# A change to a kernel

A Trainium2 kernel in Tile. Each change is traced through the code before it is run; then its result is given, and at the end why.

## The inputs

From the reference program:

~~~python
D_MODEL = 1024
BATCH = 1
SEQ = 256
DEPTH = 2
HEAD_DIM = 64
A_HEADS = 8
A_KV_HEADS = 2
A_GROUP = A_HEADS // A_KV_HEADS
A_WINDOW = 128
A_BLOCK = 128
A_BAND_BLOCKS = 3
B_HEADS = 8
GRID_W = 64
B_MAX_ROWS = 8
B_WIN_C = 16
B_QBLOCK_C = 16
B_KBAND_C = 32
FFN_HIDDEN = -(-8 * D_MODEL // (3 * 256)) * 256
ROPE_THETA = 10000.0
EPS = 1e-6
NEG = -1e30
A_Q_W = A_HEADS * HEAD_DIM
A_KV_W = A_KV_HEADS * HEAD_DIM
B_W = B_HEADS * HEAD_DIM
IN_WIDTHS = [A_Q_W, A_KV_W, A_KV_W, B_W, B_W, B_W, D_MODEL, D_MODEL]
IN_COLS = sum(IN_WIDTHS)
IN_SPLITS = np.cumsum(IN_WIDTHS)[:-1].tolist()
N_HEADS_A = 8
HEAD_DIM_A = 64
D_A = N_HEADS_A * HEAD_DIM_A
ATTN_PATTERNS = ((128, 1), (512, 4), (2048, 16))
ATTN_BLOCK = 128
NUM_BUCKETS = 32
MAX_DISTANCE = 2048
N_HEADS_M = 4
HEAD_DIM_M = 128
D_M = N_HEADS_M * HEAD_DIM_M
CONV_K = 4
MLSTM_CHUNK = 128
P_IN = 3 * D_A + 2 * D_M
D_FF = 2816
N_EXPERTS = 8
TOP_K = 2
D_FF_E = 3584
N_DENSE = (DEPTH + 1) // 2
N_MOE = DEPTH // 2
def setup_inputs(seed=0):
    out = dict(first_inputs(seed))
    for name, value in second_inputs(seed + 1).items():
        if name != "x":
            out[name + "_2"] = value
    return out
def setup_inputs(seed=0):
    import zlib
    import numpy as np
    out = dict(_drawn_inputs(seed))
    spreads = {}
    factors = {'attn_norm_g': 7.415,
     'q_norm_a': 8.0,
     'k_norm_a': 8.0,
     'sink_a': 8.0,
     'q_norm_b': 8.0,
     'k_norm_b': 8.0,
     'rel_bias_b': 2.836,
     'rel_bias_2': 3.507,
     'b_gate_2': 8.0,
     'conv_b_2': 8.0,
     'm_norm_g_2': 25.453,
     'router_b_2': 8.0}
    for name, (base, spread) in spreads.items():
        noise = np.random.default_rng([zlib.crc32(name.encode()), seed]).standard_normal(out[name].shape)
        drawn = base * np.exp(spread * noise) if base else spread * noise
        out[name] = __import__('jax').numpy.asarray(drawn.astype(out[name].dtype))
    for name, factor in factors.items():
        out[name] = (out[name] * factor).astype(out[name].dtype)
    return out
~~~

## The kernel

This version passes the check below. Parts that the changes do not touch are left out, as marked.

~~~python
import contextlib
import math
import numpy as np
import concourse.bass as bass
import concourse.tile as tile
from concourse import mybir
F32 = mybir.dt.float32
F32R = mybir.dt.float32r
I32 = mybir.dt.int32
BF16 = mybir.dt.bfloat16
AF = mybir.ActivationFunctionType
ALU = mybir.AluOpType
AX = mybir.AxisListType
S, D, NL, FF, FE, NE = 256, 1024, 2, 2816, 3584, 8
NEG = -1e30
ALPHA = (2.0 * NL) ** 0.25
TWO_PI = 2.0 * math.pi
MAGIC = 12582912.0
_BUFS = {
    "raw": 4, "wh": 5, "wl": 5, "s2": 24, "bc": 2, "tiny": 40, "mm": 4, "ax": 4,
    "taps": 2, "wif": 2, "bif": 2, "stats": 2, "rms": 4,
}
# ... lines 23 to 38 stand in the diff
    _at += _n * _many
_WIDE = 8192
_COLS = {}
def _constants():
    p = np.arange(128)
    cols, early = {}, {}
    cols["ident"] = np.eye(128)
    early["inv"] = np.tile((10000.0 ** (-np.arange(32, dtype=np.float64) / 32))[None, :], (128, 1))
    key = np.arange(S)[None, :]
    far = np.where(np.abs(key[:, :128] + 128 - p[:, None]) <= 128, 0.0, NEG)
    early["mask"] = np.concatenate([far.T, np.zeros((128, 128)), far], axis=1)
    low = p[None, :] <= p[:, None]
# ... lines 51 to 61 stand in the diff
        for k, v in group.items():
            _COLS[k] = (at, at + v.shape[1], where)
            at += v.shape[1]
        got.append(np.concatenate(list(group.values()), axis=1).astype(np.float32))
    return got
_CST, _EARLY = _constants()
def _multiplicity():
    p = np.arange(128)[:, None]
    dist = np.concatenate([p - np.arange(128)[None, :], p + 128 - np.arange(256)[None, :]], axis=1)
    c = (
        ((dist >= 0) & (dist <= 128)).astype(int)
# ... lines 73 to 75 left out
    return np.where(c > 0, np.log(np.maximum(c, 1)), NEG).astype(np.float32)
class _Nothing:
    shape = (128, 1)
    def __getattr__(self, name):
        return self
    def __call__(self, *a, **k):
        return self
    def __getitem__(self, i):
        return self
    def __enter__(self):
        return self
    def __exit__(self, *a):
        return None
    def __gt__(self, o):
        return self
class Weights:
    def __init__(self):
        self.pieces, self.parts = [], []
        self.size = {}
    def add(self, blocks, w, e):
        name = "wpre" if e is None else "wexp"
        per, sub = 2048 // w, 1024 // w
        for i in range(0, len(blocks), per):
            part = blocks[i : i + per]
            n = len(part)
            key = (name, e)
            at = self.size.get(key, 0)
            self.size[key] = at + 128 * n * w
            for j in range(0, n, sub):
                self.parts.append((len(self.pieces), j, min(sub, n - j)))
            self.pieces.append((name, e, at, n, w, part))
class Stream:
    def __init__(self, k, order, e=None):
        self.k, self.order, self.e = k, order, e
        self.used = self.split = self.loaded = self.over = 0
        self.raw, self.ready = {}, {}
        self.to_pool = 0
        self.done, self.held, self.lead = -1, True, _AHEAD
        self.slots, last, used = [], {}, {}
        ring, cycles = [], [["raw"] * _BUFS["raw"]]
        wide = e is None
        for i, piece in enumerate(order.pieces):
            if wide and piece[0] == "wexp":
                ring, wide, cycles = [], False, _CYCLES[:]
# ... lines 120 to 128 left out
            self.slots.append((a, last.get(slot, -1)))
            last[slot] = i
    def room(self, a, n, w):
        k = self.k
        if a == "raw":
            return [k.tl(k.ring, "raw", [128, n, w])], n
        if a == "bc":
            return [k.row(1024).rearrange("p (n w) -> p n w", w=w) for _ in range(2)], 1024 // w
        if a == "xT":
            raw = k.tl(k.keep, "xTl", [128, 8, S], F32R).bitcast(F32)
# ... lines 139 to 141 left out
        at = 2048 * int(a)
        return [k.wide[:, at : at + n * w].rearrange("p (n w) -> p n w", w=w)], n
    def load(self, upto):
        k = self.k
        while self.loaded < len(self.order.pieces) and (self.loaded < upto if upto else self.slots[self.loaded][1] <= self.done):
            if self.held and self.slots[self.loaded][0] in ("bc", "xT"):
                return
            name, e, at, n, w, _ = self.order.pieces[self.loaded]
            size = 128 * n * w
            a = self.slots[self.loaded][0]
# ... lines 152 to 158 stand in the diff
                step = per if 0 < self.loaded < len(self.order.pieces) - 1 else 1024 // w
                for j in range(0, per, step):
                    k.nc.sync.dma_start(raw[:, j : j + step], src[:, per * i + j : per * i + j + step])
            self.raw[self.loaded] = tiles, per
            self.loaded += 1
    def ahead(self, upto):
        k = self.k
        nc = k.nc
        parts = self.order.parts
        while self.split < min(upto, len(parts)):
            p, j, m = parts[self.split]
            self.load(p + 1)
            (tiles, per), w = self.raw[p], self.order.pieces[p][4]
            wh = k.tl(k.ring, "wh", [128, m, w], F32R)
            wl = k.tl(k.ring, "wl", [128, m, w], F32R)
# ... lines 174 to 176 left out
            for i in range(0, m, step):
                h, l = wh[:, i : i + step], wl[:, i : i + step]
                raw = tiles[(j + i) // per][:, (j + i) % per : (j + i) % per + step]
                nc.scalar.copy(h, raw)
                engine.tensor_tensor(l, raw, h.bitcast(F32), op=ALU.subtract)
            self.ready[self.split] = [(wh[:, i], wl[:, i]) for i in range(m)]
            self.split += 1
            if self.split == len(parts) or parts[self.split][0] != p:
# ... lines 185 to 187 left out
    def next(self):
        self.used += 1
        self.ahead(max(self.used, min(self.used + self.lead, self.over + _BUFS["wh"])))
        return self.ready.pop(self.used - 1)
    def release(self):
        self.over += 1
        self.ahead(min(self.used + self.lead, self.over + _BUFS["wh"]))
class Transposed:
    def __init__(self, k, make):
        self.k, self.make = k, make
        self.tiles = None
        self.gens, self.r, self.rh = {}, [None, None], [None, None]
    def parts(self):
        if self.tiles is None:
            k = self.k
            self.tiles = [k.tl(k.keep, tag, [128, 8, S], F32R) for tag in ("xTh", "xTl")]
        return self.tiles
    def feed(self, t, n):
        self.gens[t, n] = None
        self.gens[t, n] = self.k.go(self.make(t, n, self))
    def cut(self, t, n, src):
        hi, lo = (a[:, 4 * n : 4 * n + 4, 128 * t : 128 * t + 128] for a in self.parts())
        self.k.split_T(lambda i: src[:, 128 * i : 128 * i + 128], 4, hi, lo)
    def all(self):
        self.k.finish(*self.gens.values())
    def __call__(self, t, k):
        self.k.finish(self.gens[t, k // 4])
        hi, lo = self.parts()
        return hi[:, k, 128 * t : 128 * t + 128], lo[:, k, 128 * t : 128 * t + 128]
class Kernel:
    def __init__(self, tc, io, upto="all", orders=None):
        self.tc, self.nc, self.io = tc, tc.nc, io
        self.upto = upto
        self.dry = orders is None
        self.orders = [Weights(), Weights()] if orders is None else orders
        self.order = self.orders[0]
        self.stream = None if self.dry else Stream(self, self.order)
# ... lines 225 to 230 stand in the diff
            return _Nothing()
        return pool.tile(list(shape), dt, tag=tag, name=f"{tag}_{self.uid}", bufs=_BUFS.get(tag, 1))
    def s2(self, *shape, dt=F32):
        return self.tl(self.work, "s2", [128, *shape], dt)
    def row(self, *shape):
        return self.tl(self.work, "bc", [128, *shape])
    def tiny(self, *shape):
        return self.tl(self.small, "tiny", [128, *shape])
    def ax(self, *shape):
        return self.tl(self.psum, "ax", [128, *shape])
    def mm(self, *shape):
        return self.tl(self.psum, "mm", [128, *shape])
    def c(self, name):
        a, b, early = _COLS[name]
        return self.early[:, a:b] if early else self.cst[:, a:b]
    def w(self, name, i=0):
        at, n = _ROOM[name]
        return self.wide[:, at + n * i : at + n * i + n]
    def bcast_row(self, dst, src, queue=None):
        (queue or self.nc.gpsimd).dma_start(dst, src.partition_broadcast(128))
    def go(self, gen):
        self.side.append(gen)
        self.step(gen)
        return gen
# ... lines 255 to 263 left out
    def wait(self, name):
        for _ in range(_WAIT[name]):
            yield
    def until(self, *gens):
        while any(g in self.side for g in gens):
            yield
    def finish(self, *gens):
        for g in gens:
            while g in self.side:
                self.tick()
    def begin(self, blocks, w=512, e=None):
        if self.dry:
            self.order.add(blocks, w, e)
    def parts(self, n, w=512):
        sub = 1024 // w
        for j in range(0, n, sub):
            m = min(sub, n - j)
            yield j, ([(_Nothing(), _Nothing())] * m if self.dry else self.stream.next())
    def used(self):
        if not self.dry:
            self.stream.release()
    def mac(self, out, x, w, first, last):
        nc = self.nc
        (xh, xl), (wh, wl) = x, w
        nc.tensor.matmul(out, xh, wh, start=first, stop=False)
        nc.tensor.matmul(out, xh, wl, start=False, stop=False)
        nc.tensor.matmul(out, xl, wh, start=False, stop=last)
    def project(self, lhs, nk, cols, done, k0=0, w=512, outer=0):
        self.begin([(128 * (k0 + k), cols) for k in range(nk)], w)
        sub = 1024 // w
        out = [None, None]
        def part(t, j, blocks):
            if out[t] is None:
                out[t] = self.mm(w)
            for i, b in enumerate(blocks):
                k = j + i
                self.mac(out[t], lhs(t, k), b, k == 0, k == nk - 1)
            if j + len(blocks) == nk:
                done(t, out[t])
            self.tick()
        it = list(range(0, nk, sub))
        inner = len(it) - outer
        gen = self.parts(nk, w)
# ... lines 307 to 311 left out
        rest = []
        for j, blocks in gen:
            part(0, j, blocks)
            rest.append((j, blocks))
        for j, blocks in rest:
            part(1, j, blocks)
            self.used()
    def project_T(self, xT, arr, l, c0, done):
        nc = self.nc
        self.begin([(128 * k, [(arr, (l,), c0, 512)]) for k in range(8)])
        out = [self.mm(2, S) for _ in range(2)]
        xT.all()
        hi, lo = xT.parts()
        for j, blocks in self.parts(8):
            for c in range(4):
                o = out[c // 2][:, c % 2]
                z = slice(128 * c, 128 * c + 128)
                for i, (wh, wl) in enumerate(blocks):
                    k = j + i
                    kw = dict(skip_group_check=True)
                    nc.tensor.matmul(o, wh[:, z], hi[:, k], start=k == 0 and c % 2 == 0, stop=False, **kw)
                    nc.tensor.matmul(o, wh[:, z], lo[:, k], start=False, stop=False, **kw)
                    nc.tensor.matmul(o, wl[:, z], hi[:, k], start=False, stop=k == 7, **kw)
# ... lines 335 to 339 left out
    def evac(self, dst, src):
        nc = self.nc
        self.ev += 1
        if self.ev % 2:
            nc.scalar.copy(dst, src)
        else:
            nc.vector.tensor_copy(dst, src)
    def rstd(self, ss, shape, scale, eps):
        nc = self.nc
        r = self.tiny(*shape)
        nc.gpsimd.tensor_scalar(r, ss, scale, eps, op0=ALU.mult, op1=ALU.add)
# ... lines 351 to 361 stand in the diff
        else:
            nc.scalar.activation(hi, ps, AF.Copy, scale=scale)
            nc.vector.scalar_tensor_tensor(lo, ps, scale, hi.bitcast(F32), op0=ALU.mult, op1=ALU.subtract)
    def to_T(self, src, n, dst):
        nc = self.nc
        ps = self.ax(n, 128)
        for i in range(n):
            nc.tensor.transpose(ps[:, i], src(i), self.c("ident"))
        self.evac(dst, ps)
    def plain(self, t, n, xT):
        z = slice(512 * n, 512 * n + 512)
        yield from self.wait("p")
        xT.cut(t, n, self.x[t][:, z])
    def scaled(self, g, name="x"):
        ss = [self.tiny(2) for _ in range(2)]
        def f(t, n, xT):
# ... lines 378 to 381 left out
            junk = self.w("junk").bitcast(BF16)
            nc.scalar.activation(junk, self.x[t][:, z], AF.Square, accum_out=ss[t][:, n : n + 1])
            if n:
                s = ss[t]
                r = self.tl(self.small, "rms", [128, 2])
# ... lines 387 to 391 left out
            yield from self.wait(name)
            xT.cut(t, n, xg)
        return f
    def normed(self, g, b, routed=False):
        st = [self.tiny(2, 6) for _ in range(2)]
        def f(t, n, xT):
# ... lines 398 to 401 left out
            if n == 0:
                yield from self.until_set(xT.gens, (t, 1))
                yield from self.until(xT.gens[t, 1])
                return
            mv = self.tiny(2)
            V.bn_aggr(mv, st[t])
            r = self.rstd(mv[:, 1:2], (1,), 1.0, 1e-5)
            if t == 0 and not self.dry:
                self.stream.to_pool = _POOL
            Z = [slice(512 * i, 512 * i + 512) for i in range(2)]
            for z in Z:
                V.scalar_tensor_tensor(x[:, z], x[:, z], mv[:, 0:1], g[:, z], op0=ALU.subtract, op1=ALU.mult)
            for z in Z:
                V.scalar_tensor_tensor(x[:, z], x[:, z], r, b[:, z], op0=ALU.mult, op1=ALU.add)
            for i in range(2):
                yield from self.wait("n1" if i else "n0")
# ... lines 418 to 423 left out
    def until_set(self, d, key):
        while key not in d:
            yield
    def rope_tables(self):
        nc = self.nc
        pos = self.tiny(2)
        V = nc.gpsimd
# ... lines 431 to 438 left out
        V.tensor_scalar(n, n, MAGIC, None, op0=ALU.subtract)
        V.tensor_scalar(nh, n, 1.0 / 4096, MAGIC, op0=ALU.mult, op1=ALU.add)
        V.tensor_scalar(nh, nh, MAGIC, 4096.0, op0=ALU.subtract, op1=ALU.mult)
        V.tensor_tensor(nl, n, nh, op=ALU.subtract)
        rest, parts = TWO_PI, []
# ... lines 444 to 453 left out
        V.tensor_scalar(n, n, MAGIC, None, op0=ALU.subtract)
        for v in parts:
            less(n, v)
        yield from self.wait("t")
# ... lines 458 to 469 left out
        V = self.nc.vector
# ... lines 471 to 484 left out
        nc.scalar.activation(q, v, AF.Square, scale=scale)
        nc.vector.reduce_sum(ss, q, axis=AX.X)
        r = self.rstd(ss, (nh,), 1.0 / 64, 1e-6)
        nc.gpsimd.tensor_scalar(r, r, scale, None, op0=ALU.mult)
# ... lines 489 to 494 left out
        V = self.nc.vector
# ... lines 496 to 504 left out
        V.tensor_tensor(out, qn, sw, op=ALU.add)
    def softmax_pair(self, t, h0, q, k, v, bias, nk, sink, o):
        nc = self.nc
        V = nc.vector
        nt = nk // 128
        ps = self.ax(2, nk)
# ... lines 511 to 514 left out
        yield from self.wait("s0")
# ... lines 516 to 524 left out
        yield from self.wait("s1")
# ... lines 526 to 533 left out
        yield from self.wait("s2")
# ... lines 535 to 539 left out
        yield from self.wait("s3")
# ... lines 541 to 545 left out
    def attention(self, name, deps, q, k, v, bias, nk, sink, y, beside=None):
        yield from self.until(*deps())
        yield from self.wait(name)
        jobs = [(t, h0) for t in range(2) for h0 in (0, 1, 4, 5)]
        live = []
# ... lines 551 to 571 left out
    def heads_out(self, o, y, t):
        y[t] = None
        yield from self.wait("o")
        hi, lo = self.s2(4, 128, dt=F32R), self.s2(4, 128, dt=F32R)
# ... lines 576 to 578 left out
    def ffn(self, xT, gate_up, down, first, nxt):
        nc = self.nc
        (ga, gi, g0), (ua, ui, u0) = gate_up
# ... lines 582 to 585 left out
        for seg in (6, 5):
            uT = {}
            def hidden(j, t, ps):
                u = self.s2(2, 256)
                if xT.r[t] is None:
                    nc.scalar.activation(u[:, 0], ps[:, 0:256], AF.Silu)
                    nc.vector.tensor_tensor(u[:, 1], ps[:, 256:512], u[:, 0], op=ALU.mult)
                else:
                    nc.scalar.activation(u[:, 0], ps[:, 0:256], AF.Silu, scale=xT.r[t])
                    nc.vector.scalar_tensor_tensor(u[:, 1], ps[:, 256:512], xT.r[t], u[:, 0], op0=ALU.mult, op1=ALU.mult)
                yield from self.wait("u")
                d = self.s2(4, 128, dt=F32R)
                self.split_T(lambda i: u[:, 1, 128 * i : 128 * i + 128], 2, d[:, 0:2], d[:, 2:4])
                uT[j, t] = d
            gens = {}
            def start(j):
                return lambda t, ps: gens.__setitem__((j, t), self.go(hidden(j, t, ps)))
            for j in range(done, done + seg):
                cols = [(ga, gi, g0 + 256 * j, 256), (ua, ui, u0 + 256 * j, 256)]
# ... lines 605 to 610 left out
            last = done + seg == nj
# ... lines 612 to 622 left out
    def branches(self, G, which, l):
        V = self.nc.vector
        for br, (wait, y, arr, side) in enumerate(which):
            def lhs(t, k):
                self.finish(wait)
# ... lines 628 to 637 left out
    def mix(self, G, t, n):
        yield from self.wait("mix")
        hi, lo = self.s2(4, 128, dt=F32R), self.s2(4, 128, dt=F32R)
        self.split_T(lambda i: G[t][:, 512 * n + 128 * i : 512 * n + 128 * i + 128], 4, hi, lo, scale=0.5)
        self.mixed_T[t, n] = hi, lo
    def mixed_lhs(self, t, k):
        self.finish(self.mixed[t, k // 4])
        hi, lo = self.mixed_T[t, k // 4]
# ... lines 646 to 650 left out
    def first_block(self, l, xT, nxt, heads):
        nc = self.nc
        V = nc.vector
# ... lines 654 to 656 left out
        bias = self.w("bias")
        nc.gpsimd.dma_start(bias, io["bias_b"][l])
        bias = bias.rearrange("p (a b) -> p a b", a=8)
# ... lines 660 to 662 left out
        G = [self.tl(self.keep, f"gate{t}", [128, 2 * D]) for t in range(2)]
# ... lines 664 to 668 left out
        def prep_q(t, ps):
# ... lines 670 to 677 left out
            yield from self.wait("q")
# ... lines 679 to 682 left out
        def prep_k(t, ps):
# ... lines 684 to 689 left out
            yield from self.wait("k")
# ... lines 691 to 697 left out
        self.project(xT, 8, W(1792, 512), keep_v, outer=4)
# ... lines 699 to 701 left out
        self.project(xT, 8, W(512, 256), later(prep_k), w=256)
# ... lines 703 to 712 left out
        def prep_b(dst, gain):
            def f(t, ps):
                qn = yield from self.head_norm(ps, 8, xT.r[t])
                V.tensor_tensor(qn, qn, gain[:, None].to_broadcast([128, 8, 64]), op=ALU.mult)
                yield from self.wait("b")
# ... lines 718 to 739 left out
        xT = Transposed(self, self.scaled(g))
# ... lines 741 to 749 left out
        V = nc.vector
        e, z, q, p = [self.tiny(*shape) for _ in range(4)]
        V.tensor_scalar(e, f, -1.0, None, op0=ALU.mult)
        V.tensor_tensor(e, e, f, op=ALU.min)
        nc.scalar.activation(e, e, AF.Exp)
        yield
        V.tensor_scalar(z, e, 2.0, None, op0=ALU.add)
        V.reciprocal(z, z)
        V.tensor_tensor(z, z, e, op=ALU.mult)
        V.tensor_tensor(q, z, z, op=ALU.mult)
# ... lines 760 to 765 left out
        V.tensor_tensor(p, p, z, op=ALU.mult)
        V.tensor_scalar(e, f, 0.0, None, op0=ALU.min)
        V.tensor_tensor(e, e, p, op=ALU.subtract)
        yield
        return e
    def conv(self, ps, taps, h, xx, wait):
        nc = self.nc
        V = nc.vector
# ... lines 774 to 779 left out
        nc.scalar.activation(th, a, AF.Tanh, scale=0.5)
        yield
        V.scalar_tensor_tensor(a, th, 1.0, a, op0=ALU.add, op1=ALU.mult)
        xx[h] = d
    def mlstm(self, l, deps, xx, thz, mg, bif, wif, out):
        nc = self.nc
        V, T = nc.vector, nc.tensor
# ... lines 787 to 793 left out
        yield from self.wait("m0")
        xms, xcs = [xx[h][:, 0] for h in range(4)], [xx[h][:, 1] for h in range(4)]
        qk, vT = [], []
        for h in range(4):
# ... lines 798 to 803 left out
            yield from self.wait("m1")
        for h0 in range(0, 4, 2):
# ... lines 806 to 810 left out
            yield from self.wait("m2")
        psg = self.ax(2, 8)
        for t in range(2):
            z = slice(128 * t, 128 * t + 128)
            for i in range(12):
                src = (qk[i % 4][:, 0], qk[i % 4][:, 1], vT[i % 4])[i // 4]
# ... lines 817 to 820 left out
        yield from self.wait("m3")
        vv = self.w("v129").rearrange("p (n h d) -> p n h d", n=4, h=4)
        vx = []
        for t in range(2):
# ... lines 825 to 831 left out
            yield from self.wait("m4")
        ps = self.ax(4, 128)
# ... lines 834 to 836 left out
        nc.scalar.activation(kt, ps, AF.Copy, scale=sc)
        lf = yield from self.log_sigmoid(gf, (2, 4))
        yield from self.wait("m15")
        ps = self.ax(3, 4)
# ... lines 841 to 847 left out
        yield from self.wait("m5")
        C, ends = None, []
        for t in range(2):
# ... lines 851 to 861 left out
            yield from self.wait("m6")
# ... lines 863 to 865 left out
            yield from self.wait("m7")
# ... lines 867 to 880 left out
            yield from self.wait("m8")
            V.scalar_tensor_tensor(W, pss, sc, A, op0=ALU.mult, op1=ALU.mult)
            yield from self.wait("m9")
# ... lines 884 to 889 left out
            yield from self.wait("m10")
            if t == 0:
                V.tensor_tensor(kt, kt, A[:, :, 127:128].to_broadcast([128, 4, 128]), op=ALU.mult)
                yield from self.wait("m11")
# ... lines 894 to 899 left out
            else:
                for h0 in range(0, 4, 2):
# ... lines 902 to 906 left out
                    yield from self.wait("m12")
            ends.append(self.go(self.mlstm_out(t, num, em, thz[t], mg, out)))
        yield from self.until(*ends)
    def mlstm_out(self, t, num, em, thz, mg, out):
        nc = self.nc
        V = nc.vector
# ... lines 913 to 915 left out
        V.tensor_tensor(den, den, em, op=ALU.max)
# ... lines 917 to 924 left out
        yield from self.wait("m13")
# ... lines 926 to 928 left out
        V.tensor_tensor(f, f, mg, op=ALU.mult)
        V.scalar_tensor_tensor(f, thz, 1.0, f, op0=ALU.add, op1=ALU.mult)
        yield from self.wait("m14")
        hi, lo = self.s2(4, 128, dt=F32R), self.s2(4, 128, dt=F32R)
# ... lines 933 to 939 left out
    def last_rows(self, l):
        nc = self.nc
        rows = self.s2(512)
        for i, src in enumerate((self.io["ln_g"][l, 1], self.io["ln_b"][l, 1])):
            for n in range(2):
                at = 32 * (2 * i + n)
                nc.gpsimd.dma_start(rows[at : at + 1], src[512 * n : 512 * n + 512].rearrange("(o c) -> o c", o=1))
        yield from self.wait("r")
        self.rows = [self.row(D) for _ in range(2)]
# ... lines 949 to 954 left out
    def second_block(self, l, xT):
        nc, io = self.nc, self.io
        V = nc.vector
# ... lines 958 to 972 left out
        bias = self.bias2
        G = [self.tl(self.keep, f"gate{t}", [128, 2 * D]) for t in range(2)]
# ... lines 975 to 986 left out
        def keep(dst, scale):
            def f(c, ps):
                d = self.s2(2, S)
                nc.scalar.activation(d, ps, AF.Copy, scale=scale)
                dst[c // 2] = d
            return f
# ... lines 993 to 1007 left out
        for n in range(2):
            bg = self.row(D)
            self.bcast_row(bg, io["b_gate"][l, n])
            for j in range(2):
                def gate(t, ps):
# ... lines 1013 to 1021 left out
        xT = Transposed(self, self.normed(g, b, l % 2 == 1))
# ... lines 1023 to 1039 left out
    def last_norm(self, st, g, b):
        nc = self.nc
        V = nc.vector
# ... lines 1043 to 1048 left out
        for t in range(2):
            x = self.x[t]
            for z in Z:
                V.scalar_tensor_tensor(x[:, z], x[:, z], mv[t][:, 0:1], g[:, z], op0=ALU.subtract, op1=ALU.mult)
# ... lines 1053 to 1055 left out
    def load_router(self):
        nc, io = self.nc, self.io
        V = nc.vector
        rw = self.s2(8, 8)
        nc.gpsimd.dma_start(rw, io["router_w"])
        rs = self.tl(self.small, "r_w", [128, 8, 16], F32R)
        nc.scalar.copy(rs[:, :, 0:8], rw)
        V.tensor_tensor(rs[:, :, 8:16], rw, rs[:, :, 0:8].bitcast(F32), op=ALU.subtract)
        rb = self.tl(self.small, "r_b", [16, 1])
        nc.gpsimd.dma_start(rb, io["router_b"])
        self.router = rs, rb
        self.counts = self.tl(self.small, "r_c", [128, 256], BF16)
        nc.gpsimd.tensor_copy(self.counts[:, 0:128], self.c("supper"))
        nc.gpsimd.tensor_copy(self.counts[:, 128:256], self.c("ones"))
    def routed(self, xT):
        nc = self.nc
        T = nc.tensor
        rs, rb = self.router
        ps = self.ax(2, 128)[0:16]
        for i, a in enumerate(xT.parts()):
            for k in range(8):
                T.matmul(ps.rearrange("p t c -> p (t c)"), rs[:, k], a[:, k], start=i == k == 0, stop=i == 1 and k == 7)
        both = self.s2(2, 128)[0:16]
        nc.vector.tensor_scalar(both, ps, rb, None, op0=ALU.add)
        self.logits = self.ax(2, 8)
        for t in range(2):
            T.matmul(self.logits[:, t], both[:, t], self.c("fold")[0:16], start=t == 0, stop=True, skip_group_check=True)
    def split_x(self, t):
        nc = self.nc
        if t == 0:
            self.xh = self.tl(self.keep, "gate0", [128, 2, D], F32R)
            self.xl = self.tl(self.keep, "gate1", [128, 2, D], F32R)
        nc.scalar.copy(self.xh[:, t], self.x[t])
        nc.gpsimd.tensor_tensor(self.xl[:, t], self.x[t], self.xh[:, t].bitcast(F32), op=ALU.subtract)
    def route(self):
        nc = self.nc
        V, T = nc.vector, nc.tensor
        bc = [128, 2, 8]
        rev = self.c("rev8")[:, None].to_broadcast(bc)
        def top(L):
            v, at, oh = self.tiny(2), self.tiny(2), self.tiny(2, 8)
            V.reduce_max(v, L, axis=AX.X)
            V.tensor_tensor(oh, L, v[:, :, None].to_broadcast(bc), op=ALU.is_equal)
            V.tensor_tensor(oh, oh, rev, op=ALU.mult)
            V.reduce_max(at, oh, axis=AX.X)
            V.tensor_tensor(oh, oh, at[:, :, None].to_broadcast(bc), op=ALU.is_equal)
            return v, oh
        keep = lambda n, dt=F32: self.tl(self.small, n, [128, 2, 8], dt)
        gate, sel, key = keep("r_gate"), keep("r_sel", BF16), keep("r_key")
        L = self.tiny(2, 8)
        v1, o1 = top(self.logits)
        V.scalar_tensor_tensor(L, o1, -3e38, self.logits, op0=ALU.mult, op1=ALU.add)
        v2, o2 = top(L)
        V.tensor_tensor(sel, o1, o2, op=ALU.add)
        ps = self.ax(3, 8)
        before, ones = self.counts[:, 0:128], self.counts[:, 128:256]
        T.matmul(ps[:, 0], before, sel[:, 0], start=True, stop=True)
        T.matmul(ps[:, 1], ones, sel[:, 0], start=True, stop=False)
        T.matmul(ps[:, 1], before, sel[:, 1], start=False, stop=True)
# ... lines 1115 to 1120 stand in the diff
            e, w = self.tiny(2), self.tiny(2)
            V.tensor_tensor(e, v2, v1, op=ALU.subtract)
            nc.scalar.activation(e, e, AF.Exp)
            V.tensor_scalar(w, e, 1.0, None, op0=ALU.add)
            V.reciprocal(w, w)
            V.tensor_tensor(e, e, w, op=ALU.mult)
            V.tensor_tensor(o1, o1, w[:, :, None].to_broadcast(bc), op=ALU.mult)
            V.tensor_tensor(o2, o2, e[:, :, None].to_broadcast(bc), op=ALU.mult)
            V.tensor_tensor(gate, o1, o2, op=ALU.add)
# ... lines 1130 to 1147 stand in the diff
            ps = self.ax(512)
            z = slice(512 * n, 512 * n + 512)
            i = 0
            for t in range(2):
                for src in (self.xh, self.xl):
                    T.matmul(ps, oh[:, t], src[:, t, z], start=i == 0, stop=i == 3)
                    i += 1
            rows.append(self.s2(512))
            self.evac(rows[n], ps)
# ... lines 1157 to 1186 stand in the diff
            nc.scalar.copy(yh, ps)
            V.tensor_tensor(yl, ps, yh.bitcast(F32), op=ALU.subtract)
            yield from self.wait("y")
            for t in range(2):
                ps = self.ax(512)
                T.matmul(ps, oh[:, 2 + t], yh, start=True, stop=False)
                T.matmul(ps, oh[:, 2 + t], yl, start=False, stop=True)
                xs = self.x[t][:, 512 * n : 512 * n + 512]
                V.scalar_tensor_tensor(xs, ps, gate[:, t], xs, op0=ALU.mult, op1=ALU.add)
                added(t, n)
                yield
        y = [self.mm(512) for _ in range(2)]
        nk = FE // 128
        done = 0
        for seg in _SEG:
            end = done + seg == FE // 256
            if end:
                nxt = between()
            for j in range(done, done + seg):
                self.begin([(128 * k, [("exp_w13_2", (0,), 256 * j, 256), ("exp_w13_2", (0,), FE + 256 * j, 256)]) for k in range(8)], e=e)
                ps = self.mm(512)
# ... lines 1208 to 1216 stand in the diff
            for n in range(2):
                self.begin([(128 * k, [("exp_w2_2", (0,), 512 * n, 512)]) for k in range(2 * done, 2 * (done + seg))], e=e)
                for k0, blocks in self.parts(2 * seg):
# ... lines 1220 to 1227 stand in the diff
                    self.used()
            done += seg
        return nxt, last
    def moe(self, xT, l):
        nc, tc = self.nc, self.tc
        V = nc.vector
        xT.all()
        rest = self.route()
# ... lines 1236 to 1242 stand in the diff
        if not self.dry:
            self.stream.held, self.stream.lead = False, _BUFS["wh"]
            self.stream.load(0)
            self.stream.ahead(self.stream.used + self.stream.lead)
            self.stream.lead = _LEAD
        st = [self.tl(self.small, f"r_st{t}", [128, 2, 6]) for t in range(2)]
        for e in range(NE):
            end = e + 1 == NE
# ... lines 1251 to 1264 stand in the diff
                gen = self.go(self.gather(col(self.key, 0), got))
                _, last = self.expert(-1, (gen, got), col(self.gate, 0), lambda: None, lambda t, n: None)
                self.finish(last)
                for a in (self.key, self.gate):
                    spare = self.tiny(2, 8)
                    V.tensor_copy(spare, a)
                    V.tensor_copy(a[:, :, 0:7], spare[:, :, 1:8])
            for t in range(2):
                for n in range(2):
                    V.bn_stats(st[t][:, n], self.x[t][:, 512 * n : 512 * n + 512])
        self.last_norm(st, *self.rows)
    @contextlib.contextmanager
    def again(self, e):
        before = self.order, self.stream
        self.order = self.orders[1]
        self.stream = None if self.dry else Stream(self, self.order, e)
        yield
        self.order, self.stream = before
    def run(self):
        nc, tc, io = self.nc, self.tc, self.io
        with tc.tile_pool(name="keep", bufs=1) as self.keep, tc.tile_pool(name="ring", bufs=1) as self.ring, \
             tc.tile_pool(name="work", bufs=1) as self.work, tc.tile_pool(name="small", bufs=1) as self.small, \
             tc.tile_pool(name="psum", bufs=4, space=bass.MemoryType.PSUM) as self.psum, tc.manual_schedule():
            self.pos = self.tl(self.small, "posi", [128, 2], I32)
            nc.gpsimd.dma_start(self.pos, io["pos"])
            self.wide = self.tl(self.work, "wide", [128, _WIDE])
            self.early = self.w("early")
            heads = self.heads_g(0)
            self.x = [self.tl(self.keep, f"x{t}", [128, D]) for t in range(2)]
            self.cst = self.tl(self.keep, "cst", [128, _CST.shape[1]])
# ... lines 1295 to 1300 left out
            if not self.dry:
# ... lines 1302 to 1305 left out
            if not self.dry:
                self.stream.load(3)
            nc.sync.dma_start(self.early, io["early"])
            nc.sync.dma_start(self.cst[:, 128:], io["cst"][:, 128:])
            self.mhalf = self.tl(self.small, "mhalf", [128, 1])
            nc.gpsimd.memset(self.mhalf, -0.5)
            xT = Transposed(self, self.scaled(g, "x0"))
            xT.feed(0, 0)
            xT.all()
            if not self.dry:
                self.stream.ahead(1)
            xT.feed(0, 1)
            if not self.dry:
# ... lines 1319 to 1322 left out
            self.tables = self.go(self.rope_tables())
# ... lines 1324 to 1342 left out
def _bias_b(rb):
# ... lines 1344 to 1352 left out
    at = np.where(valid, dr * rb.shape[3] + np.clip(dc, 0, 30), n)
    flat = np.concatenate([rb.reshape(2, 8, n), np.full((2, 8, 1), NEG, np.float32)], axis=2)
    got = flat[:, :, at]
# ... lines 1356 to 1387 left out
def _pack(out, order, inp, name, e):
    for n, at_e, at, nb, w, part in order.pieces:
        if (n, at_e) != (name, e):
            continue
        rows = []
        for k0, cols in part:
# ... lines 1394 to 1396 left out
def build(inp, upto="all"):
# ... lines 1398 to 1400 left out
    io = {k: nc.dram_tensor(f"in_{k}", v.shape, mybir.dt.from_np(v.dtype), kind="ExternalInput").ap() for k, v in arrays.items()}
    sizes = {"wpre": (sum(int(np.prod(inp[k].shape)) for k in _PRE),), "wexp": (NE, 3 * D * FE)}
    for k, shape in sizes.items():
        io[k] = nc.dram_tensor(f"in_{k}", shape, F32, kind="ExternalInput").ap()
    io["out"] = nc.dram_tensor("out_0_dram", (S, D), F32, kind="ExternalOutput").ap()
    dry = Kernel(_Nothing(), {k: _Nothing() for k in io}, upto)
# ... lines 1407 to 1420 left out
~~~

## The check

Each version is built for the chip and then run in the instruction-level simulator with its race detector on. The run must end, and the outputs must be finite and agree with the reference within bounds. A version can fail by a data race, a semaphore race, a deadlock, NaN or inf, wrong values, a read of memory that it has not written, or a refusal by the build. The simulator fills memory that was never written with NaN and refuses most reads of bytes that still belong to an earlier tile. Tile gives a tile its slot at its first write; tiles of one tag take their slots in the order in which the code first writes them, while other ready work may be reordered; a deadlock over slots is found when the kernel is built.

## Change 1, to the kernel above

~~~diff
--- before.py
+++ after.py
@@ -23,16 +23,19 @@
 _AHEAD = 3
 _START = 1
 _SEG = [6, 4, 4]
+_RANK = [0, 4, 1, 5, 2, 6, 3, 7]
+_SMALL = 64
+_ROOMS = [_SMALL if r > 3 else 128 for r in _RANK]
 _PAIRS = 3
 _LEAD = 4
 _BESIDE = 1
 _POOL = 2
-_WAIT = {"m15": 4, "x0": 4, "t": 13, "r": 31, "g": 3, "g0": 7, "h": 3, "y": 3, "p": 2, "a0": 4, "a1": 0, "a2": 2, "q": 9, "k": 6, "b": 11, "s0": 0, "s1": 2, "s2": 2, "s3": 2, "o": 2, "mix": 3, "u": 5, "x": 3, "n0": 4, "n1": 1, "m0": 4, "m1": 1, "m2": 1, "m3": 0, "m4": 0, "m5": 2, "m6": 3, "m7": 3, "m8": 1, "m9": 4, "m10": 0, "m11": 3, "m12": 0, "m13": 7, "m14": 5}
+_WAIT = {"m15": 4, "x0": 4, "t": 13, "r": 31, "g": 3, "g0": 7, "h": 3, "h2": 4, "y": 3, "p": 2, "a0": 4, "a1": 0, "a2": 2, "q": 9, "k": 6, "b": 11, "s0": 0, "s1": 2, "s2": 2, "s3": 2, "o": 2, "mix": 3, "u": 5, "x": 3, "n0": 4, "n1": 1, "m0": 4, "m1": 1, "m2": 1, "m3": 0, "m4": 0, "m5": 2, "m6": 3, "m7": 3, "m8": 1, "m9": 4, "m10": 0, "m11": 3, "m12": 0, "m13": 7, "m14": 5}
 _FIRST, _THEN = ["0", "1", "2", "3", "s2a"], ["raw"] * _BUFS["raw"] + ["bc", "xT"]
 _CYCLES = [_FIRST + ["s2b", "s2c", "s2d"] + _THEN]
 _ROOM, _at = {}, 0
 for _name, _n, _many in (
-    ("bias", 3072, 1), ("v129", 2064, 1), ("m_g", 512, 1), ("junk", 256, 1), ("early", 800, 1),
+    ("bias", 3072, 1), ("v129", 2064, 1), ("m_g", 512, 1), ("junk", 256, 1), ("early", 928, 1),
     ("rope", 64, 3), ("gain", 128, 4), ("heads", 264, 2), ("gqb", 64, 2),
 ):
     _ROOM[_name] = (_at, _n)
@@ -51,11 +54,16 @@
     early["cmask"] = np.where(low, 0.0, NEG)
     early["cmaskT"] = np.where(low.T, 0.0, NEG)
     early["upper"] = (p[:, None] <= p[None, :]).astype(float)
-    cols["supper"] = (p[:, None] < p[None, :]).astype(float)
+    early["supper"] = (p[:, None] < p[None, :]).astype(float)
     cols["ones"] = np.ones((128, 128))
     cols["iota"] = np.tile(p[None, :] + 1.0, (128, 1))
     cols["fold"] = (p[:, None] % 8 == np.arange(8)[None, :]).astype(float)
     cols["rev8"] = np.tile((8.0 - np.arange(8))[None, :], (128, 1))
+    cols["iota2"] = np.tile(p[None, :] % _SMALL + 1.0, (128, 1))
+    cols["fold2"] = (p[:, None] % _SMALL == np.arange(_SMALL)[None, :]).astype(float)
+    cols["index8"] = np.tile(np.arange(8.0)[None, :], (128, 1))
+    cols["tie8"] = np.tile(np.where(np.arange(8) == 0, 1000.0, -np.arange(8) / 16.0)[None, :], (128, 1))
+    cols["rank8"] = np.tile(np.array(_RANK, float)[None, :], (128, 1))
     got = []
     for group, where in ((cols, False), (early, True)):
         at = 0
@@ -152,7 +160,7 @@
             if name == "wpre":
                 src = k.io[name][at : at + size].rearrange("(p n c) -> p n c", p=128, n=n)
             else:
-                e = self.e if e < 0 else e
+                e = self.e if e < 0 else k.place(e)
                 src = k.io[name][bass.ds(e, 1), at : at + size].rearrange("o (p n c) -> (o p) n c", p=128, n=n)
             tiles, per = self.room(a, n, w)
             for i, raw in enumerate(tiles):
@@ -225,6 +233,7 @@
         self.uid = 0
         self.ev = 0
         self.side = []
+        self.places = {0: 0}
     def tl(self, pool, tag, shape, dt=F32):
         self.uid += 1
         if self.dry:
@@ -351,11 +360,12 @@
         mh = self.mhalf
         nc.gpsimd.tensor_tensor(r, r, mh.to_broadcast([128, *shape]), op=ALU.pow)
         return r
-    def split_T(self, src, n, hi, lo, scale=None):
+    def split_T(self, src, n, hi, lo, scale=None, m=128):
         nc = self.nc
         ps = self.ax(n, 128)
         for i in range(n):
             nc.tensor.transpose(ps[:, i], src(i), self.c("ident"))
+        ps = ps[:, :, 0:m]
         if scale is None:
             nc.scalar.copy(hi, ps)
             nc.vector.tensor_tensor(lo, ps, hi.bitcast(F32), op=ALU.subtract)
@@ -1115,6 +1125,9 @@
         V.scalar_tensor_tensor(key, ps[:, 0:2], 1.0, sel, op0=ALU.add, op1=ALU.mult)
         self.gate, self.key = gate, key
         self.most = self.tl(self.small, "r_most", [128, 1], I32)
+        self.which = self.tl(self.small, "r_which", [128, 8], I32)
+        self.rooms = self.tl(self.small, "r_rooms", [128, 8])
+        self.gates, self.keys = keep("r_gates"), keep("r_keys")
         def rest():
             for _ in range(14):
                 yield
@@ -1130,18 +1143,47 @@
             ps = self.ax(8)
             T.matmul(ps, ones, sel[:, 0], start=True, stop=False)
             T.matmul(ps, ones, sel[:, 1], start=False, stop=True)
-            most = self.tiny(1)
-            V.reduce_max(most, ps, axis=AX.X)
+            n, rank, over, most, at = self.tiny(8), self.tiny(8), self.tiny(8), self.tiny(1), self.tiny(8)
+            every = [128, 8, 8]
+            V.tensor_tensor(n, ps, self.c("tie8"), op=ALU.add)
+            more, place = self.s2(8, 8), self.s2(8, 8)
+            V.tensor_tensor(more, n[:, None, :].to_broadcast(every), n[:, :, None].to_broadcast(every), op=ALU.is_gt)
+            V.reduce_sum(rank, more, axis=AX.X)
+            V.tensor_scalar(self.rooms, rank, 3.5, _SMALL - 128.0, op0=ALU.is_gt, op1=ALU.mult)
+            V.tensor_scalar(self.rooms, self.rooms, 128.0, None, op0=ALU.add)
+            V.tensor_tensor(over, ps, self.rooms, op=ALU.subtract)
+            V.reduce_max(most, over, axis=AX.X)
+            V.tensor_scalar(most, most, 256.0, None, op0=ALU.add)
             V.tensor_copy(self.most, most)
+            yield
+            V.tensor_tensor(
+                place, rank[:, None, :].to_broadcast(every), self.c("rank8")[:, :, None].to_broadcast(every), op=ALU.is_equal
+            )
+            V.tensor_tensor(more, place, self.c("index8")[:, None, :].to_broadcast(every), op=ALU.mult)
+            V.reduce_sum(at, more, axis=AX.X)
+            V.tensor_copy(self.which, at)
+            yield
+            both = [128, 2, 8, 8]
+            for src, dst in ((key, self.keys), (gate, self.gates)):
+                got = self.s2(2, 8, 8)
+                V.tensor_tensor(got, place[:, None].to_broadcast(both), src[:, :, None, :].to_broadcast(both), op=ALU.mult)
+                V.reduce_sum(dst, got, axis=AX.X)
+                yield
         for t in range(2):
             nc.gpsimd.tensor_scalar(self.x[t], self.x[t], ALPHA, None, op0=ALU.mult)
         return rest()
-    def gather(self, key, got):
+    def place(self, i):
+        if i not in self.places:
+            self.places[i] = self.nc.values_load(
+                self.which[0:1, i : i + 1], engines=(mybir.EngineType.SP,), min_val=0, max_val=NE - 1
+            )
+        return self.places[i]
+    def gather(self, key, got, room=128):
         nc = self.nc
         V, T = nc.vector, nc.tensor
         oh = self.s2(4, 128, dt=F32R)
         for t in range(2):
-            V.tensor_scalar(oh[:, t], self.c("iota"), key[:, t], None, op0=ALU.is_equal)
+            V.tensor_scalar(oh[:, t], self.c("iota" if room == 128 else "iota2"), key[:, t], None, op0=ALU.is_equal)
         yield from self.wait("g0")
         rows = []
         for n in range(2):
@@ -1157,30 +1199,53 @@
             yield
         while not self.free:
             yield
-        both = self.tl(self.keep, "xTh", [128, 2, 8, 128], F32R)
+        both = self.tl(self.keep, "xTh", [128, 2, 8, 128] if room == 128 else [128, 8, 2, room], F32R)
         for n in range(2):
             yield from self.wait("g")
             z = slice(4 * n, 4 * n + 4)
-            self.split_T(lambda i: rows[n][:, 128 * i : 128 * i + 128], 4, both[:, 0, z], both[:, 1, z])
+            parts = (both[:, 0, z], both[:, 1, z]) if room == 128 else (both[:, z, 0], both[:, z, 1])
+            self.split_T(lambda i: rows[n][:, 128 * i : 128 * i + 128], 4, *parts, m=room)
         ps = self.ax(2, 128)
         for t in range(2):
             T.transpose(ps[:, t], oh[:, t].bitcast(F32), self.c("ident"))
         nc.scalar.copy(oh[:, 2:4], ps)
-        got += [oh, both[:, 0], both[:, 1]]
-    def expert(self, e, got, gate, between, added):
+        got += [oh, both]
+    def expert(self, e, got, gate, between, added, room=128):
         nc = self.nc
         V, T = nc.vector, nc.tensor
         gen, parts = got
         self.finish(gen)
-        oh, xh, xl = (_Nothing(),) * 3 if self.dry else parts
+        oh, xT = (_Nothing(),) * 2 if self.dry else parts
         hT, gens = {}, {}
+        many = room == 128
+        def product(out, a, b, k, first, last):
+            if many:
+                self.mac(out, (a[:, 0, k], a[:, 1, k]), b, first, last)
+                return
+            x = a[:, k].rearrange("p two c -> p (two c)")
+            T.matmul(out, x, b[0], start=first, stop=False)
+            T.matmul(out, x, b[1], start=False, stop=last)
+        def hidden_few(j, ps):
+            u = self.s2(512)
+            nc.scalar.copy(u, ps)
+            yield from self.wait("h2")
+            ps = self.ax(4, room)
+            for i in range(4):
+                T.matmul(ps[:, i], u[:, 128 * i : 128 * i + 128], self.c("fold2"), start=True, stop=True)
+            u = self.s2(2, 2, room)
+            nc.scalar.activation(u[:, 0], ps[:, 0:2], AF.Silu)
+            V.tensor_tensor(u[:, 1], ps[:, 2:4], u[:, 0], op=ALU.mult)
+            d = self.s2(2, 2, room, dt=F32R)
+            nc.scalar.copy(d[:, :, 0], u[:, 1])
+            V.tensor_tensor(d[:, :, 1], u[:, 1], d[:, :, 0].bitcast(F32), op=ALU.subtract)
+            hT[j] = d
         def hidden(j, ps):
             u = self.s2(2, 256)
             nc.scalar.activation(u[:, 0], ps[:, 0:256], AF.Silu)
             V.tensor_tensor(u[:, 1], ps[:, 256:512], u[:, 0], op=ALU.mult)
             yield from self.wait("h")
-            d = self.s2(4, 128, dt=F32R)
-            self.split_T(lambda i: u[:, 1, 128 * i : 128 * i + 128], 2, d[:, 0:2], d[:, 2:4])
+            d = self.s2(2, 2, 128, dt=F32R)
+            self.split_T(lambda i: u[:, 1, 128 * i : 128 * i + 128], 2, d[:, 0], d[:, 1])
             hT[j] = d
         def scatter(n, ps):
             yh, yl = self.s2(512, dt=F32R), self.s2(512, dt=F32R)
@@ -1208,9 +1273,9 @@
                 for k0, blocks in self.parts(8):
                     for i, b in enumerate(blocks):
                         k = k0 + i
-                        self.mac(ps, (xh[:, k], xl[:, k]), b, k == 0, k == 7)
+                        product(ps, xT, b, k, k == 0, k == 7)
                     if k == 7:
-                        gens[j] = self.go(hidden(j, ps))
+                        gens[j] = self.go((hidden if many else hidden_few)(j, ps))
                     self.tick()
                     self.used()
             self.free = end
@@ -1220,8 +1285,7 @@
                     for i, b in enumerate(blocks):
                         k = 2 * done + k0 + i
                         self.finish(gens[k // 2])
-                        d = hT[k // 2]
-                        self.mac(y[n], (d[:, k % 2], d[:, 2 + k % 2]), b, k == 0, k == nk - 1)
+                        product(y[n], hT[k // 2], b, k % 2, k == 0, k == nk - 1)
                     if k == nk - 1:
                         last = self.go(scatter(n, y[n]))
                     self.tick()
@@ -1236,7 +1300,9 @@
         col = lambda a, e: a[:, :, e : e + 1]
         def gather(e):
             got = []
-            return self.go(self.gather(col(self.key, e), got)), got
+            if e:
+                self.finish(rest)
+            return self.go(self.gather(col(self.keys if e else self.key, e), got, _ROOMS[e])), got
         self.free = True
         got = gather(0)
         self.go(rest)
@@ -1251,14 +1317,15 @@
             if end:
                 self.go(self.last_rows(l))
             got, last = self.expert(
-                e, got, col(self.gate, e),
+                e, got, col(self.gates if e else self.gate, e),
                 lambda: None if end else gather(e + 1),
                 lambda t, n: V.bn_stats(st[t][:, n], self.x[t][:, 512 * n : 512 * n + 512]) if end else None,
+                _ROOMS[e],
             )
         self.finish(*self.side)
-        n = nc.values_load(self.most[0:1, 0:1], min_val=0, max_val=S)
-        with tc.If(n > 128):
-            V.tensor_scalar(self.key, self.key, -128.0, None, op0=ALU.add)
+        n = nc.values_load(self.most[0:1, 0:1], min_val=0, max_val=2 * S)
+        with tc.If(n > 256):
+            V.tensor_tensor(self.key, self.key, self.rooms[:, None, :].to_broadcast([128, 2, 8]), op=ALU.subtract)
             with tc.For_i(0, NE) as e, self.again(e):
                 got = []
                 self.free = True
~~~

### Trace

1. The diff by hunk.
- Constants: `_RANK`, `_SMALL = 64`, `_ROOMS`; `"h2": 4`; `early` room grows from 800 to 928.
- `_constants`: `supper` moves to `early`; `iota2`, `fold2`, `index8`, `tie8`, `rank8` join `cst`.
- `Stream.load`: the DRAM row index becomes `k.place(e)`.
- `Kernel`: `self.places`; `split_T` gains `m`.
- `route`: tiles `r_which`, `r_rooms`, `r_gates`, `r_keys`; a ranking in `rest()` on tags `tiny` and `s2`.
- `gather`: `iota2` and an `xTh` tile of shape [128, 8, 2, room] for small rooms.
- `expert`: `product`, `hidden_few`, and a new layout for `d`.
- `moe`: sorted keys and gates, `finish(rest)`, threshold 256, subtraction of `rooms`.

2. Space in `wide`. The rooms sum to 3072+2064+512+256+928+192+512+528+128 = 8192, equal to `_WIDE`. The early columns are 32+384+128+128+128+128 = 928, so the DMA shape matches its view.

3. SBUF growth. `cst` loses 128 columns and gains 128+64+8+8+8 = 216, so +352 bytes. The small tiles add 32+32+64+64 = 192 bytes. The large tags come to about 200 KiB of the roughly 208 KiB that the Trainium skill's SBUF page gives as usable. The rest (`taps`, `wif`, `stats`, other tags) sits in left-out lines, so no total can be formed. Growth is 544 bytes; a refusal stays possible but nothing printed shows it.

4. Is `supper` still intact when it is read? `load_router` copies `self.c("supper")` into `r_c`; `early` occupies columns 5904 to 6832 of `wide`, under slots "2" and "3". Expert weights land there once the stream has passed the last `wpre` pieces. Both accesses are to one tile, so an order exists; which one is traced first depends on the call of `load_router`, which is left out. The masks in the same region must likewise survive the second mLSTM. This stays the one unseen point.

5. The ranking, by hand. `more[e, j] = n[j] > n[e]`, summed over j, gives the number of larger experts. `tie8` adds -e/16, exact in fp32, so all n differ, and 1000 puts expert 0 at rank 0. `place[i, e] = rank[e] == _RANK[i]`; i = 0 gives expert 0, agreeing with `places = {0: 0}` and with `gather(0)` using the unsorted key. `at[i]` is the expert index, 0 to 7, within `max_val=NE - 1`. `rooms[e]` is 128 for ranks 0 to 3, else 128-64 = 64, matching `_ROOMS` at place i.

6. Operand forms. `got` is a [128,2,8,8] product: three free dimensions on each side. `over` takes `ps` from PSUM and `rooms` from SBUF, one PSUM input. The reductions write fp32, and both I32 tiles are filled by copies.

7. Is `which` written before `place(1)` reads it? Each expert has 14 x 2 + 7 x 2 = 42 pieces, and the cycle has 5+3+4+2 = 14 slots. Piece 42 therefore waits on about piece 28, reached in the w2 part of segment 2, after some 50 ticks. `rest` has 14 waits, computes counts and `most` at step 15, `place` and `which` at step 16, then two more products. Expert 0's gather alone spends about 15 ticks, so `V.tensor_copy(self.which, at)` is traced long before the load. The read of `r_which` by SP is then an ordinary tracked dependency, and no weight DMA it delays is needed by that copy.

8. Are `keys` and `gates` ready? `if e: self.finish(rest)` runs before `gather(e + 1)` takes its first step, so both are complete in trace order.

9. Small gather. `iota2` is p % 64 + 1, so slots s and s+64 both select a token. All 128 rows of `ps` are written; `split_T` keeps columns 0:64 and fills `both[:, z, 0]` and `both[:, z, 1]` for both n. The tile is 4 KiB inside the 8 KiB `xTh` tag, and every byte is written before `product` reads `a[:, k]` as 128 contiguous columns.

10. Small product. Output rows 0–63 hold hi·(wh+wl), rows 64–127 hold lo·(wh+wl). The gate must not be applied to the halves separately: `hidden_few` copies `ps` raw, folds with `fold2` and only then runs Silu. Output i is [128, 64]; i = 0,1 are gate, 2,3 are up, matching `ps[:, 0:2]` and `ps[:, 2:4]`. Each fold matmul is a one-matmul group in its own columns; the Trainium skill's PSUM page says `first_mm` clears bits and not data, so earlier columns survive.

11. Down product and scatter. `hT[:, k%2]` is hi then lo, 128 columns. Rows s and s+64 of y are partial sums, and the transposed one-hot has ones in both rows, so the scatter matmul adds them. In the large form, `d[:, 0, k]` and `d[:, 1, k]` match `split_T(..., d[:, 0], d[:, 1])`.

12. Slots of `s2`. Could `place`, `more` and `got` exhaust 24? If the four `s2a` to `s2d` rooms hold 4 tiles each, 8 remain. `rest` reaches them when `gather(0)` ends, with `oh` and at most two rows: 1+2+2 = 5, then `oh`, `place`, `got` and an early `u`, still under 8. In `hidden_few` at j = 5: five `hT`, `oh`, the second `u` and `d` make 8, the same as the old `u` plus `d`. The `h2` wait of 4 ends on the fourth tick, before the next `u` is made. The room lines are left out, but the peak does not rise.

13. Overflow. `most` = max(count - room) + 256, at most 448, inside `2 * S`; `> 256` means somebody overflowed. A rank above 3 has at least four experts as large except for expert 0's forced place; three larger peers bound it to 512/4 = 128, leaving 64. Large rooms leave at most 128. The loop uses room 128 and unsorted `key`, `gate` and `self.e`, consistent with `rooms` indexed by expert.

14. Dry run. `_Nothing` absorbs `rearrange`, slices and `>`; `place` is called only from a real stream, and `oh, xT` unpack two items.

15. No printed line yields a fault. The riskiest new access is SP's read of `r_which` for expert weights; `V.tensor_copy(self.which, at)`, traced some fifty ticks earlier, closes it. Remaining doubt lies in the small SBUF growth and the unseen call of `load_router`. The forecast is a pass.

Verdict before the run: it passes the check (chance of passing: 80 in 100).

### Result

The version deadlocked.

~~~text
DeadlockException: Deadlock detected!
Tile s2_2864_13729 (needed by I-13730, InstTensorCopy from kernel.py::1239) is waiting for a slot of tag 's2' of pool 'work' (bufs=24); all of that tag's slots are held by s2_2457_12276, s2_2779_13446, s2_2785_13466, s2_2786_13467, s2_2787_13468, s2_2788_13469, s2_2793_13494, s2_2794_13495, s2_2795_13496, s2_2796_13497, s2_2803_13525, s2_2804_13526, s2_2805_13527, s2_2806_13528, s2_2810_13552, s2_2813_13562, s2_2816_13571, s2_2817_13572, s2_2818_13573, s2_2819_13574, s2_2822_13590, s2_2833_13627, s2_2848_13677, s2_2863_13726.
Tile xTl_2867_13736 (needed by I-13737, InstDMACopy from kernel.py::169) is waiting for a slot of tag 'xTl' of pool 'keep' (bufs=1); all of that tag's slots are held by xTl_2758_13349.
If the tiles on a line above must be live at the same time, raise bufs= for their tag or give some of them another tag.
  line 1485, in kernel: nc, arrays = build({k: np.asarray(v) for k, v in inputs.items()})
  line 1475, in build: with tile.TileContext(nc) as tc:
~~~

## Trying a fix

Line 1239 is `nc.scalar.copy(d[:, :, 0], u[:, 1])` in `hidden_few`. By the code's order the 24 holders are four stream rooms (16), `oh` of this expert and the next (2457, 2779), the next gather's two `rows` (2810, 2822), `d` of j = 10 to 12 (2813, 2833, 2848) and the second `u` (2863). `d` of j = 13 is a 25th. PE's next w2 products need it and precede the transposes that free `rows`. The `xTl` load queues behind stream splits. The old `hidden` released `u` after its transposes, before `d` was written; change 1 reads `u` from SBUF to make `d`. Step 12 missed that this overlap is new. In expert 7, `last_rows` likely gives the same excess at j = 5. The second `u` and `d` need one slot: each is 1 KiB, and the tag has 2 KiB.

~~~diff
--- before.py
+++ after.py
@@ -1233,8 +1233,9 @@
             for i in range(4):
                 T.matmul(ps[:, i], u[:, 128 * i : 128 * i + 128], self.c("fold2"), start=True, stop=True)
-            u = self.s2(2, 2, room)
+            both = self.s2(4, 2, room, dt=F32R)
+            u = both[:, 2:4].bitcast(F32)
             nc.scalar.activation(u[:, 0], ps[:, 0:2], AF.Silu)
             V.tensor_tensor(u[:, 1], ps[:, 2:4], u[:, 0], op=ALU.mult)
-            d = self.s2(2, 2, room, dt=F32R)
+            d = both[:, 0:2]
             nc.scalar.copy(d[:, :, 0], u[:, 1])
             V.tensor_tensor(d[:, :, 1], u[:, 1], d[:, :, 0].bitcast(F32), op=ALU.subtract)
~~~

Two `oh`, two `rows`, three older `d` and the shared tile make 8, plus 16 rooms: 24. The shared tile is 4 x 2 x 64 x 4 = 2048 bytes, so the tag does not grow. The halves are disjoint, and `product` reads only `d`. The later `yh` can wait for a row, since PE can reach the transposes once `d` exists. Risks are the mixed F32 and F32R views and faults hidden by the deadlock; a pass is likelier. Chance of passing: 75 in 100.

The patched version was refused by the build.

~~~text
DOES NOT COMPILE: [INTERNAL_ERROR] [NCC_INLA001] Unhandled exception with message: === BIR verification failed ===
Reason: Instruction output is consumed by FP32r matmult I-13010 but is not rounded to FP32r
Instruction: I-12764
Opcode: Activation
Instruction Source: (Activation: I-12764)Source Kernel "build:"File "kernel.py",line 1237
Output index: 0
Argument AP:
Access Pattern: [[512,128],[1,128]]
Offset: 256
Memory Location: {s2_2585_12763}@SB<0,195104>(128x2048)#Internal DebugInfo: <s2_2585_12763||[128, 4, 2, 64]>
[cut]
~~~

### A second try, on top of the first

The run shows the deadlock gone, but the patch fell short. Line 1237 is now `nc.scalar.activation(u[:, 0], ps[:, 0:2], AF.Silu)`. The message puts its output at offset 256 of the [128, 4, 2, 64] tile `s2_2585`, which is the plain F32 half, 128 values wide. A matmul of `product` reads the other half as F32R, and the build requires rounding of what is written to that memory location; the disjoint halves did not help, and the message is cut after this. Rounding `u` would spoil the hi/lo split. So `u` and `d` get separate tiles that are not live together. The product can overwrite the up half in `ps`, which is PSUM and F32. Then `u` holds only the Silu and its last read precedes the first write of `d`, as in the old `hidden`. A new tag would need SBUF space whose total is not printed.

~~~diff
--- before.py
+++ after.py
@@ -1233,11 +1233,10 @@
             for i in range(4):
                 T.matmul(ps[:, i], u[:, 128 * i : 128 * i + 128], self.c("fold2"), start=True, stop=True)
-            both = self.s2(4, 2, room, dt=F32R)
-            u = both[:, 2:4].bitcast(F32)
-            nc.scalar.activation(u[:, 0], ps[:, 0:2], AF.Silu)
-            V.tensor_tensor(u[:, 1], ps[:, 2:4], u[:, 0], op=ALU.mult)
-            d = both[:, 0:2]
-            nc.scalar.copy(d[:, :, 0], u[:, 1])
-            V.tensor_tensor(d[:, :, 1], u[:, 1], d[:, :, 0].bitcast(F32), op=ALU.subtract)
+            u = self.s2(2, room)
+            nc.scalar.activation(u, ps[:, 0:2], AF.Silu)
+            V.tensor_tensor(ps[:, 2:4], ps[:, 2:4], u, op=ALU.mult)
+            d = self.s2(2, 2, room, dt=F32R)
+            nc.scalar.copy(d[:, :, 0], ps[:, 2:4])
+            V.tensor_tensor(d[:, :, 1], ps[:, 2:4], d[:, :, 0].bitcast(F32), op=ALU.subtract)
             hT[j] = d
         def hidden(j, ps):
~~~

At j = 13 the Silu tile makes 24 holders, and the multiply that frees it does not depend on `d`, so `d` takes its slot. Each Vector instruction has one PSUM input and 4-byte elements, and the separate `d` tile receives F32R writes only. No SBUF is added. The `ax` slot is held until `d` is written, which needs no other `ax` tile. Remaining risk is a runtime fault that neither run has reached. Chance of passing: 82 in 100.

The patched version passed the check.

The pass confirms that this order fits 24 `s2` slots once `u` and `d` no longer overlap; the patched version was not run on a chip. It cures the fault and drops no part of the change, but the `ax` tile now stays live until `d` is written. "128 values wide" fits only the write to `u[:, 0]`; the half spans 2 x 2 x 64 = 256. The excess named for expert 7 was not tested alone.

## Why change 1 failed

The rule that decides the case is in the check's text: a tile takes its slot at its first write, and one tag's tiles are first written in the code's order. That a slot comes free only after the last reader is inferred, and the deadlock message and the two later runs agree with it. The old `hidden` was protected because `split_T` copied `hi` from PSUM. The refused build adds its own rule: what an FP32r matmul consumes has to be rounded where it is written. There it was applied to the whole tile, since the refused write lay in the half that `product` does not read.

On a chip. The build stops while the instructions are being ordered, so no program exists and nothing reaches a chip.

The trace in hindsight. Step 12 is wrong. It counted j = 5 of the first segment and closed with "the same as the old `u` plus `d`", as if the old form kept both live. The printed `split_T` shows otherwise: `nc.tensor.transpose(ps[:, i], src(i), ...)` is the last read of `u`.

It also never counted the last segment, though `nxt = between()` starts the next gather there and `self.free = end` comes after the loop. That adds an `oh` and two `rows`: 1 + 1 + 2 + 3 + `u` + `d` = 9, above the 8 that the same step had computed.

"The peak does not rise" was therefore false, and so was step 15's "No printed line yields a fault". Step 12's four tiles for each room agree with the message. The lines that make the rooms are left out, so the 16 are read from its four runs of four consecutive tile numbers. Its `h2` argument concerned only the first `u`, which the fold matmuls release. The patched version restores the old lifetime by keeping the product in `ps`.

To carry over. When a change makes a tile from another tile of the same tag, as where a PSUM-sourced copy becomes one from SBUF, recount that tag with source and destination both live, in every segment, including the one where the next iteration's gathered rows are already held.
